# A change to a kernel

A Trainium2 kernel in Tile. Each change is traced through the code before it is run; then its result is given, and at the end why.

## The inputs

From the reference program:

~~~python
D_MODEL = 2048
BATCH = 1
SEQ = 512
DEPTH = 1
DEC_BATCH = 8
DEC_SEQ = 1
PAST_LEN = 2048
PAGE_SIZE = 128
N_META = 16
HEAD_DIM = 64
N_Q_HEADS = 16
N_KV_HEADS = 4
Q_PER_KV = N_Q_HEADS // N_KV_HEADS
ATTN_WIDTH = N_Q_HEADS * HEAD_DIM
KV_WIDTH = N_KV_HEADS * HEAD_DIM
WINDOW = 128
BLOCK = 128
ROPE_THETA = 10000.0
SSM_WIDTH = D_MODEL // 2
SSM_GROUP = 16
N_SSM_GROUPS = SSM_WIDTH // SSM_GROUP
SSM_STATE = 64
EPS = 1e-6
Q_END = ATTN_WIDTH
K_END = Q_END + KV_WIDTH
V_END = K_END + KV_WIDTH
ZA_END = V_END + ATTN_WIDTH
U_END = ZA_END + SSM_WIDTH
ZS_END = U_END + SSM_WIDTH
GA_END = ZS_END + D_MODEL
IN_WIDTH = GA_END + D_MODEL
IN_SPLITS = (Q_END, K_END, V_END, ZA_END, U_END, ZS_END, GA_END)
kernel_name = "hybrid_swa_sink_s5_meta_decode_step"
~~~

The reference program's inputs, by name, type and shape:

~~~text
x_prompt: float32 [1, 512, 2048]
x_sample: float32 [8, 1, 2048]
cache_win_k: float32 [1, 8, 128, 4, 64]
cache_win_v: float32 [1, 8, 128, 4, 64]
cache_meta_k: float32 [1, 8, 16, 4, 64]
cache_meta_v: float32 [1, 8, 16, 4, 64]
state_ssm_re: float32 [1, 8, 64, 64]
state_ssm_im: float32 [1, 8, 64, 64]
meta_tokens: float32 [16, 2048]
norm_gain: float32 [1, 2048]
w_in: float32 [1, 2048, 8704]
q_norm_gain: float32 [1, 64]
k_norm_gain: float32 [1, 64]
sinks: float32 [1, 16]
a_re: float32 [1, 64, 64]
a_im: float32 [1, 64, 64]
log_dt: float32 [1, 64]
b_re: float32 [1, 64, 64, 16]
b_im: float32 [1, 64, 64, 16]
c_re: float32 [1, 64, 16, 64]
c_im: float32 [1, 64, 16, 64]
d_skip: float32 [1, 1024]
w_glu: float32 [1, 1024, 1024]
b_glu: float32 [1, 1024]
w_attn_out: float32 [1, 1024, 2048]
w_ssm_out: float32 [1, 1024, 2048]
w_out: float32 [1, 2048, 2048]
~~~

## The kernel

This version passes the check below. Parts that the changes do not touch are left out, as marked.

~~~python
import math
from contextlib import ExitStack
import numpy as np
import concourse.bass as bass
import concourse.tile as tile
from concourse import mybir
F32 = mybir.dt.float32
F32R = mybir.dt.float32r
I32 = mybir.dt.int32
AF = mybir.ActivationFunctionType
ALU = mybir.AluOpType
AX = mybir.AxisListType
P = 128
L = 66
NB = 2
NC = 132
CH = 268
def bc(ap, axis, n):
    a = ap.unsqueeze(axis)
    s = list(a.shape)
    s[axis] = n
    return a.to_broadcast(s)
class Mostly:
    def __init__(self, a, b):
        self.a, self.b = a, b
    def __getattr__(self, name):
        return getattr(self.a if name in ("tensor_tensor", "tensor_scalar", "tensor_copy", "memset") else self.b, name)
def acc_exp(v, pool, out, x, n):
    c = pool.tile([P, n], F32, name="ex_c")
    k = pool.tile([P, n], F32, name="ex_k")
    r = pool.tile([P, n], F32, name="ex_r")
    q = pool.tile([P, n], F32, name="ex_q")
    ki = pool.tile([P, n], I32, name="ex_i")
# ... lines 34 to 46 left out
def cmul(v, pool, out, a, br, bi, sh, tag):
    n = int(np.prod(sh))
    pat = {1: "p (r a) -> p r a", 2: "p (r a b) -> p r a b"}[len(sh)]
    kw = dict(zip("ab", sh))
    t1 = pool.tile([P, 2 * n], F32, name=tag + "1").rearrange(pat, r=2, **kw)
    t2 = pool.tile([P, 2 * n], F32, name=tag + "2").rearrange(pat, r=2, **kw)
    v.tensor_tensor(out=t1, in0=a, in1=bc(br, 1, 2), op=ALU.mult)
    v.tensor_tensor(out=t2, in0=a, in1=bc(bi, 1, 2), op=ALU.mult)
    v.tensor_tensor(out=out[:, 0], in0=t1[:, 0], in1=t2[:, 1], op=ALU.subtract)
    v.tensor_tensor(out=out[:, 1], in0=t1[:, 1], in1=t2[:, 0], op=ALU.add)
KEPT = (("prm", (3, 32)), ("lam", (2, 32)), ("lamp", (2, 4, 32)), ("Fk", (8, 32)), ("nF", (2, 32)), ("r4", (32,)),
        ("T6", (2, 32, 6)), ("T11", (2, 32, 11)), ("car", (2, 32)))
NKEPT = sum(int(np.prod(s)) for _, s in KEPT)
def shaped(ap, sh):
    n = "abc"[:len(sh)]
    return ap if len(sh) == 1 else ap.rearrange(f"p ({' '.join(n)}) -> p {' '.join(n)}", **dict(zip(n, sh)))
class Places:
    def __init__(self, flats, spots):
        self.free, self.spots, self.at = [[f, 0] for f in flats], dict(spots), {}
    def take(self, n):
        for f in self.free:
            if f[1] + n <= f[0].shape[1]:
                f[1] += n
                return f[0][:, f[1] - n:f[1]]
        raise ValueError("no place")
    def tile(self, shape, dt, name=None):
        n = int(np.prod(shape[1:]))
        if name not in self.at:
            spot = self.spots.get(name)
            if spot:
                base, o = spot
                if base not in self.at:
                    self.at[base] = self.take(self.spots[base, "size"])
                self.at[name] = self.at[base][:, o:]
            else:
                self.at[name] = self.take(n)
        t = self.at[name][:, 0:n]
        return shaped(t if dt == F32 else t.bitcast(dt), shape[1:])
# ... lines 85 to 98 left out
def kept(ap):
    r, o = {}, 0
    for nm, sh in KEPT:
        n = int(np.prod(sh))
        r[nm] = shaped(ap[:, o:o + n], sh)
        o += n
    r["Fre"], r["nFre"], r["nFim"] = r["Fk"][:, 0], r["nF"][:, 0], r["nF"][:, 1]
    return r
def ssm_prep(nc, K, tmp, psum, dram, R, ident, a_prm, later):
# ... lines 108 to 110 left out
    are, aim, ldt = prm[:, 0], prm[:, 1], prm[:, 2]
    dt = tmp.tile([P, 32], F32, name="dt")
    acc_exp(v, tmp, dt, ldt, 32)
    yield 3.0
    x = tmp.tile([P, 32], F32, name="xr")
    v.tensor_tensor(out=x, in0=are, in1=dt, op=ALU.mult)
    rho = tmp.tile([P, 32], F32, name="rho")
    acc_exp(v, tmp, rho, x, 32)
    th = tmp.tile([P, 32], F32, name="th")
# ... lines 120 to 122 left out
    n = tmp.tile([P, 2, 32], F32, name="sc_n")
    k = tmp.tile([P, 2, 32], F32, name="sc_k")
    r = tmp.tile([P, 2, 32], F32, name="sc_r")
    s = tmp.tile([P, 2, 32], F32, name="sc_s")
    q = tmp.tile([P, 2, 32], F32, name="sc_q")
# ... lines 128 to 149 left out
    e1 = tmp.tile([P, 2, 32], F32, name="e1")
# ... lines 151 to 154 left out
    g = tmp.tile([P, 2, 32], F32, name="f_g")
    m2 = tmp.tile([P, 32], F32, name="f_m")
    t = tmp.tile([P, 32], F32, name="f_t")
# ... lines 158 to 163 left out
    naim = tmp.tile([P, 32], F32, name="f_n")
    v.tensor_scalar(out=naim, in0=aim, scalar1=-1.0, scalar2=None, op0=ALU.mult)
    Fq = tmp.tile([P, 2, 32], F32, name="f_q")
# ... lines 167 to 180 left out
    ft = psum.tile([P, 512], F32, name="tr")
    fts = tmp.tile([P, 2, P], F32, name="fts")
# ... lines 183 to 189 left out
    FD = dram.tile([8, 32, P], F32, name="FD")
# ... lines 191 to 197 left out
    def norm(z, sh, tag):
        nn = int(np.prod(sh))
        a = tmp.tile([P, 2 * nn], F32, name=tag + "a").rearrange("p (r a) -> p r a", r=2)
        zz = z.rearrange("p r a b -> p r (a b)") if len(sh) == 2 else z
        v.tensor_tensor(out=a, in0=zz, in1=zz, op=ALU.mult)
        v.tensor_tensor(out=a[:, 0], in0=a[:, 0], in1=a[:, 1], op=ALU.add)
        v.tensor_scalar(out=a[:, 0], in0=a[:, 0], scalar1=-0.5, scalar2=1.5, op0=ALU.mult, op1=ALU.add)
        v.tensor_tensor(out=zz, in0=zz, in1=bc(a[:, 0], 1, 2), op=ALU.mult)
    def powers(tab, z, cnt, tag):
# ... lines 207 to 209 left out
        for i in range(3):
            nz = tmp.tile([P, 2, 32], F32, name=f"{tag}z{i}")
# ... lines 212 to 226 left out
    for n in ("z2", "z4"):
        nz = tmp.tile([P, 2, 32], F32, name=n)
# ... lines 229 to 231 left out
    Z = tmp.tile([P, 2, 32], F32, name="Z")
    cmul(v, tmp, Z, zs[2], zs[1][:, 0], zs[1][:, 1], (32,), "c32_")
    Zs = yield from powers(T11, Z, 11, "zb")
    c = tmp.tile([P, 2, 32], F32, name="zc")
    c2 = tmp.tile([P, 2, 32], F32, name="zc2")
# ... lines 237 to 242 left out
def ssm_states(nc, cst, pool, R, a_h0):
    v = nc.vector
    A0, N0 = (cst.tile([P, 32, 2, 8], F32, name=n) for n in ("A0", "N0"))
    nc.sync.dma_start(out=A0, in_=a_h0)
    R["A0"], R["N0"] = A0, N0
    R["sst"] = cst.tile([P, 32, 2, 8], F32, name="sst")
    R["pst"] = cst.tile([P, 32, 2], F32, name="pst")
# ... lines 250 to 253 left out
    t1, t2 = (pool.tile([P, 2, 512], F32, name=n, bufs=1)[:, 0].rearrange("p (a r s) -> p a r s", a=32, r=2) for n in ("rt1", "rt2"))
# ... lines 255 to 260 left out
def ssm_consts(nc, pool, dram, R, D, ub, a_bT, a_bN, a_cT, e32, d_skip, later, free):
    v = nc.vector
    ps = slice(4 * ub, 4 * ub + 4)
    f4 = pool.tile([P, 2, 512], F32, name="f4", bufs=1)
# ... lines 265 to 267 left out
    bN = pool.tile([P, 4, 2, 32], F32, name="bN", bufs=1)
    nc.sync.dma_start(out=bN, in_=a_bN[:, ps])
    c = pool.tile([P, 4, 2, 32], F32, name="c", bufs=1)
# ... lines 271 to 273 left out
    t1 = pool.tile([P, 4, 2, 4, 32], F32, name="ct1", bufs=1)
    t2 = pool.tile([P, 4, 2, 4, 32], F32, name="ct2", bufs=1)
    s1 = pool.tile([P, 4, 2, 32], F32, name="s1", bufs=1)
    s2 = pool.tile([P, 4, 2, 32], F32, name="s2", bufs=1)
    bb = pool.tile([P, 4, 2, 32], F32, name="bb", bufs=1)
    def times(dst, src, x):
        nc.scalar.activation(out=dst, in_=src, func=AF.Copy, scale=x)
# ... lines 281 to 296 left out
    B = pool.tile([P, 2, 512], F32, name="B")
    nc.sync.dma_start(out=B, in_=a_bT[ub])
    CL = pool.tile([P, 4, 2, 5, 32], F32, name="CL")
# ... lines 300 to 302 left out
    r1 = pool.tile([P, 2, 512], F32, name="rt1", bufs=1)
    r2 = pool.tile([P, 2, 512], F32, name="rt2", bufs=1)
# ... lines 305 to 326 left out
    k0 = pool.tile([P, P], F32, name="k0", bufs=1)
    nc.scalar.copy(out=k0[:, 32:P], in_=kp[:, 32:P])
    v.scalar_tensor_tensor(out=k0[:, 0:32], in0=e32, scalar=d_skip[:, ub:ub + 1], in1=kp[:, 0:32], op0=ALU.mult, op1=ALU.add)
    kD = dram.tile([P, P], F32, name="kD4", bufs=2)
# ... lines 331 to 334 left out
    tab = pool.tile([P, 2, 4, L], F32, name="tab")
    x = R["T11"][:, :, ps]
    y = R["T6"][:, :, ps]
    t1 = pool.tile([P, 4, 11, 6], F32, name="rt1", bufs=1)
    t2 = pool.tile([P, 4, 11, 6], F32, name="rt2", bufs=1)
    tv = tab.rearrange("p r a (i j) -> p r a i j", j=6)
    def outer(dst, i, j):
        v.tensor_tensor(out=dst, in0=bc(x[:, i], 3, 6), in1=bc(y[:, j], 2, 11), op=ALU.mult)
# ... lines 343 to 357 left out
def ssm_load(nc, U, uD):
    src = uD.rearrange("(a q) c -> q a c", a=4)
    for r in range(4):
        s, c = divmod(r, 2)
        rows, o = U[32 * r:32 * r + 32], c * CH
        nc.gpsimd.dma_start(out=rows[:, :, 12:8 + NC], in_=src[:, :, o + 8 + 128 * s:o + 136 + 128 * s])
        nc.gpsimd.dma_start(out=rows[:, :, 8:12], in_=src[:, :, o + 4 * s:o + 4 * s + 4])
    for rows, k in ((U[0:32], 0), (U[96:128], 8 + NC)):
        for c in range(2):
            nc.gpsimd.dma_start(out=rows[:, :, k + 4 * c:k + 4 * c + 4], in_=src[:, :, c * CH + 264:c * CH + CH])
def ssm_block(nc, pool, R, D, ub, y_out, later):
    v = nc.vector
    U, T = R["U"][ub % 2], R["T"][ub % 2]
    w = pool.tile([P, NB, 4, 2, L], F32, name="w", bufs=1)
    H = R["H"]
# ... lines 373 to 377 left out
    def place(h, i, e):
        if (h, i) == (1, 0):
            return bu[2][:, 140 * e:140 * e + 140]
        return bu[e][:, 280:420] if h else bu[i][:, 140 * e:140 * e + 140]
# ... lines 382 to 385 left out
                    nc.tensor.matmul(place(h, i, e), lhsT=D["B"][:, i, 2 * h + e], rhs=U[:, 2 * h + e, 8:16 + NC],
                                     start=True, stop=True)
    yield 0.0
    yield None
    for h in range(2):
        p1 = pool.tile([P, 2, 2, NB, L], F32, name="p1", tag="rt1", bufs=1)
        p2 = pool.tile([P, 2, 2, NB, L], F32, name="p2", tag="rt2", bufs=1)
# ... lines 393 to 408 left out
    for n in range(NB):
        if n:
            g = w[:, n - 1, :, :, L - 1]
            k1 = pool.tile([P, 4, 2], F32, name="k1", bufs=1)
            k2 = pool.tile([P, 4, 2], F32, name="k2", bufs=1)
# ... lines 414 to 422 left out
    for n in range(NB):
        t1 = pool.tile([P, 4, 2, L], F32, name="rt1", bufs=1)
        t2 = pool.tile([P, 4, 2, L], F32, name="rt2", bufs=1)
# ... lines 426 to 445 left out
    ga = pool.tile([P, 4, 140], F32, name="g", bufs=1)
# ... lines 447 to 464 left out
NEG = -1.0e30
def rsqrt_dve(nc, pool, out, v_, shape, tag, end="t", iters=3):
    v = nc.vector
    t = pool.tile(shape, F32, name=tag + end)
    oi, vi = out.bitcast(I32), v_.bitcast(I32)
    v.tensor_scalar(out=oi, in0=vi, scalar1=1, scalar2=None, op0=ALU.arith_shift_right)
    v.tensor_scalar(out=oi, in0=oi, scalar1=-1.0, scalar2=1597463007.0, op0=ALU.mult, op1=ALU.add)
    for _ in range(iters):
        v.tensor_tensor(out=t, in0=v_, in1=out, op=ALU.mult)
        v.scalar_tensor_tensor(out=t, in0=t, scalar=-0.5, in1=out, op0=ALU.mult, op1=ALU.mult)
        v.scalar_tensor_tensor(out=out, in0=t, scalar=1.5, in1=out, op0=ALU.add, op1=ALU.mult)
def sample_heads(nc, pool, dram, smc, idn, raw, rk, rq, ps, later):
    v = nc.vector
    x, sw, rb = (pool.tile([P, 12, 8], F32, name=n, bufs=1) for n in ("x12", "s12", "r12"))
    qs, kvs = (pool.tile([P, n, 8], F32, name=nm, bufs=1) for nm, n in (("qs", 8), ("kvs", 4)))
# ... lines 480 to 508 left out
    qt = pool.tile([64, P], F32, name="qt", bufs=1)
    kt = pool.tile([32, P], F32, name="kt", bufs=1)
    nc.scalar.copy(out=qt, in_=ps[0:64, 0:128])
    nc.scalar.copy(out=kt, in_=ps[0:32, 128:256])
    qD = dram.tile([8, 8, P], F32, name="qD")
    kD = dram.tile([2, 8, 2, P], F32, name="kD")
# ... lines 515 to 520 left out
class Attn:
    def __init__(self, nc, pool, psum, dram, C, oT, gates, raw, rk, rq, later):
        self.nc, self.pool, self.psum, self.dram, self.C, self.oT = nc, pool, psum, dram, C, oT
        self.KH = [pool.tile([P, 4, 144], F32R, name=f"KH{i}", bufs=1) for i in range(4)]
        self.KL = [pool.tile([P, 4, 144], F32R, name=f"KL{i}", bufs=1) for i in range(4)]
        self.VV = pool.tile([P, 4, 256], F32, name="V", bufs=1)
        self.V = [self.VV[:, i] for i in range(4)]
        self.Vm = pool.tile([P, 256], F32, name="Vm", bufs=1)
        self.pm = pool.tile([P, 4, P], F32, name="pm", bufs=1)
# ... lines 530 to 533 left out
        self.held, self.later = None, later
    def load(self, i, W, row):
        nc, pool = self.nc, self.pool
        cs = slice(CH - W, CH)
        sb = pool.tile([P, 2, W], F32, name="sb")
        nc.sync.dma_start(out=sb, in_=self.raw[i][:, :, cs])
        sw = pool.tile([P, 2, W], F32, name="sw")
# ... lines 541 to 543 left out
        rb = pool.tile([P, 2 * W], F32, name="rb")
# ... lines 545 to 547 left out
    def load_q(self, kv):
        self.pre = [self.load(4 + n, 260, lambda h: self.rq[2 * n + h]) for n in (2 * kv, 2 * kv + 1)]
# ... lines 550 to 568 left out
    def keys(self, k_out):
# ... lines 570 to 572 left out
        for e in range(2):
            sb = yield from self.rope(rows[e], CH, self.C["kg"], self.C["kgs"])
            nc.sync.dma_start(out=k_out[e], in_=sb)
            for h in range(2):
                kv, own = 2 * e + h, slice(64 * h, 64 * h + 64)
                M = bc(sb[own, :, 0:8], 1, 4)
                def tm(t, part):
                    a = t[part]
                    b = a[:, :, 16:144].rearrange("p b (c s i) -> p c b s i", c=2, s=2)
                    return (b[:, 0], b[:, 1], a[:, :, 0:16].rearrange("p b (c i) -> p b c i", c=2))
                T = [sb[own, c, 8:264].rearrange("p (s b i) -> p b s i", s=2, b=4) for c in range(2)]
                KH, KL = self.KH[kv], self.KL[kv]
# ... lines 585 to 592 left out
    def values(self, e):
        nc, pool = self.nc, self.pool
        sb = pool.tile([P, 2, CH], F32, name="sv")
        nc.sync.dma_start(out=sb, in_=self.raw[2 + e])
        yield None
        vb = pool.tile([P, 4, P], F32, name="vb", tag=("po", "pp")[e], bufs=1)
# ... lines 599 to 601 left out
        mt = pool.tile([P, 4, 2, 8], F32, name="mt", bufs=1)
# ... lines 603 to 605 left out
        with self.later():
            ps, pm = (self.psum.tile([P, 512], F32, name=n) for n in ("tr", "wg"))
# ... lines 608 to 614 left out
    def queries(self, kv):
        nc, v = self.nc, self.nc.vector
        for j in range(2):
            sb = yield from self.rope(self.pre[j], 260, self.C["qg"], self.C["qgs"], True)
            for h in range(2):
                q = self.pool.tile([P, 4, P], F32R, name=f"QT{2 * j + h}", bufs=1)
# ... lines 621 to 627 left out
    def scores(self, kv, b):
        nc, pool, v, C = self.nc, self.pool, self.nc.vector, self.C
        KH = self.KH[kv].rearrange("p b k -> p (b k)")
        KL = self.KL[kv].rearrange("p b k -> p (b k)")
        k0 = 144 * (b - 1) + 16 if b else 0
        S = pool.tile([P, 4, 145], F32, name="S")
        nc.gpsimd.tensor_copy(out=S[:, :, 144], in_=C["sink"][:, 4 * kv:4 * kv + 4])
        for j in range(2):
            ps = self.psum.tile([P, 2, 512], F32, name="aux")
# ... lines 637 to 646 left out
    def softmax(self, kv, S):
        nc, pool, v, C = self.nc, self.pool, self.nc.vector, self.C
        m = pool.tile([P, 4], F32, name="m")
        v.tensor_reduce(out=m, in_=S, axis=AX.X, op=ALU.max)
        v.tensor_scalar(out=m, in0=m, scalar1=-0.125, scalar2=None, op0=ALU.mult)
        den = pool.tile([P, 4], F32, name="den")
# ... lines 653 to 656 left out
        Pn = pool.tile([P, 4, P], F32, name="Pn", bufs=1)
        Pm = pool.tile([P, 4, 16], F32, name="Pm", bufs=1)
# ... lines 659 to 662 left out
    def turn(self, kv, b, Pn, Pm):
        nc, pool, v, C = self.nc, self.pool, self.nc.vector, self.C
        ps, pv = (self.psum.tile([P, 512], F32, name=n) for n in ("tr", "wg"))
# ... lines 666 to 668 left out
        po = pool.tile([P, 4, P], F32, name="po", bufs=1)
# ... lines 670 to 674 left out
        if b:
            pp = pool.tile([P, 4, P], F32, name="pp", bufs=1)
# ... lines 677 to 679 left out
    def weigh(self, kv, b, pv, parts):
        nc = self.nc
        for i, (V, pr) in enumerate(parts):
            for e in range(2):
                nc.tensor.matmul(pv[64 * e:64 * e + 64, 0:256], lhsT=V, rhs=pr[:, e::2],
                                 start=(i == 0), stop=(i == len(parts) - 1))
        for x in range(2):
            o, g = (t[:, :, 0:256].rearrange("p c (s b i) -> p b c s i", s=2, b=4)[:, b]
                    for t in (self.oT[:, 2 * kv + x], self.zr[:, x]))
            nc.vector.tensor_tensor(out=o, in0=pv[:, 128 * x:128 * x + 128].rearrange("p (c s i) -> p c s i", c=2, s=2),
                                    in1=g, op=ALU.mult)
    def gate(self, kv):
        self.zr = self.pool.tile([P, 2, 2, 260], F32, name="zr", bufs=1)
        self.nc.sync.dma_start(out=self.zr.rearrange("p x c w -> p x (c w)"),
                               in_=self.gates[2 * kv:2 * kv + 2].rearrange("x p w -> p x w"))
    def blocks(self, kv, last):
        for b in range(4):
# ... lines 697 to 699 left out
            with self.later():
                S = self.scores(kv, b)
# ... lines 702 to 710 left out
            if b == 0:
                self.gate(kv)
                ks = slice(64 * kv, 64 * kv + 64)
                dv = self.pool.tile([P, 3, 64], F32, name="dV", bufs=1)
# ... lines 715 to 720 left out
            with self.later():
                parts = self.turn(*self.held, *self.P)
            yield 0.8
            yield None
            with self.later():
                self.weigh(*self.held, *parts)
    def sample(self, qD, kD, a_sink, a_kc, a_vc):
        nc, pool, v = self.nc, self.pool, self.nc.vector
        qv, vn = (pool.tile([P, 64], F32, name=n, bufs=1) for n in ("qv", "vn"))
        sk = pool.tile([P, 1], F32, name="sk", bufs=1)
        nc.gpsimd.dma_start(out=qv, in_=qD.rearrange("s b (e d) -> (s b e) d", e=2))
        nc.gpsimd.dma_start(out=sk, in_=a_sink)
        for r in range(4):
            nc.gpsimd.dma_start(out=vn[r::4], in_=kD[1].rearrange("s b (e d) -> (s b e) d", e=2))
        NK, CK = 144, 9
        s = pool.tile([P, NK], F32, name="ssc", bufs=1)
        new = kD[0].rearrange("s b (e d) -> (s b e) d", e=2)
        for c in range(16):
            t = pool.tile([P, CK, 64], F32, name="cache")
            n = CK if c < 15 else CK - 1
            nc.gpsimd.dma_start(out=t[:, 0:n], in_=a_kc[:, c * CK:c * CK + n])
            if n < CK:
                for r in range(4):
                    nc.gpsimd.dma_start(out=t[r::4, n], in_=new)
            v.tensor_tensor(out=t, in0=t, in1=bc(qv, 1, CK), op=ALU.mult)
            v.tensor_reduce(out=s[:, c * CK:(c + 1) * CK], in_=t, axis=AX.X, op=ALU.add)
            yield 1.5
        m = pool.tile([P, 4], F32, name="m")
        v.tensor_reduce(out=m[:, 0:1], in_=s, axis=AX.X, op=ALU.max)
        v.scalar_tensor_tensor(out=m[:, 0:1], in0=m[:, 0:1], scalar=0.125, in1=sk, op0=ALU.mult, op1=ALU.max)
        v.tensor_scalar(out=m[:, 1:2], in0=m[:, 0:1], scalar1=-1.0, scalar2=None, op0=ALU.mult)
        nc.scalar.activation(out=s, in_=s, func=AF.Exp, bias=m[:, 1:2], scale=0.125, accum_out=m[:, 2:3])
        nc.scalar.activation(out=m[:, 3:4], in_=sk, func=AF.Exp, bias=m[:, 1:2])
        v.tensor_tensor(out=m[:, 2:3], in0=m[:, 2:3], in1=m[:, 3:4], op=ALU.add)
        v.reciprocal(out=m[:, 2:3], in_=m[:, 2:3])
        v.tensor_scalar(out=s, in0=s, scalar1=m[:, 2:3], scalar2=None, op0=ALU.mult)
        o = pool.tile([P, 2, 64], F32, name="o_s", bufs=1)
        for c in range(16):
            t = pool.tile([P, 4, NK - 1], F32, name="cache")
            self.after = nc.gpsimd.dma_start(out=t, in_=a_vc[:, 4 * c:4 * c + 4]).ins
            v.tensor_tensor(out=t, in0=t, in1=bc(s[:, 0:NK - 1], 1, 4), op=ALU.mult)
            v.tensor_reduce(out=o[:, 0, 4 * c:4 * c + 4], in_=t, axis=AX.X, op=ALU.add)
            yield 1.5
        v.scalar_tensor_tensor(out=o[:, 0], in0=vn, scalar=s[:, NK - 1:NK], in1=o[:, 0], op0=ALU.mult, op1=ALU.add)
        v.tensor_copy(out=o[:, 1], in_=o[:, 0])
        yield None
        zs = pool.tile([P, 8, 2, 4], F32, name="zs", tag="qv", bufs=1)
        for c in range(2):
            nc.gpsimd.dma_start(out=zs[:, :, c], in_=self.gates[:, :, 260 * c + 256:260 * c + 260].rearrange("b p w -> p b w"))
        ps = self.psum.tile([P, 2, 512], F32, name="aux")
        with self.later():
            nc.tensor.transpose(out=ps[:, 0, 0:128], in_=o.rearrange("p a d -> p (a d)"), identity=self.C["idn"])
        for e in range(2):
            part = slice(64 * e, 64 * e + 64)
            src = ps[part, 0, 0:128].rearrange("p (c j b e) -> p e b c j", c=2, j=4, e=2)[:, e]
            for c in range(2):
                v.scalar_tensor_tensor(out=self.oT[part, :, c, 256:260], in0=src[:, :, c], scalar=4.0, in1=zs[part, :, c],
                                       op0=ALU.mult, op1=ALU.mult)
        yield 0.0
NUNIT = 176
BUDGET = 5.8
GBUDGET = 0.4
BUDGET2, BUDGET3, BUDGET4 = 5.2, 2.8, 4.2
HIGH = 4000
ATTC = (("kg", 1), ("kgs", 1), ("qg", 1), ("qgs", 1), ("mown", P), ("mprev", P), ("bd64", 4), ("sink", 16))
NXR = 10
NWARM = 9
NA, NQ = 4, 13
XORDER = list(range(16, 24)) + list(range(16)) + list(range(32, 40)) + list(range(24, 32)) + list(range(40, 48))
ORDER1 = [(k, 0) for k in "xuhuhuhhuhhuhhuhhuhhu"]
for _k in "hu":
    for _n, _i in enumerate([i for i, o in enumerate(ORDER1) if o[0] == _k]):
        ORDER1[_i] = (_k, _n)
class Background:
    def __init__(self, tc, lanes=3):
        self.tc, self.after = tc, ()
        self.lanes = [[] for _ in range(lanes)]
        self.credit, self.fair, self.cap = 0.0, True, 3.0
    def add(self, gen, lane=0):
        self.lanes[lane].append(gen)
    def step(self, budget):
        self.credit = min(self.credit, self.cap) + budget
        ways = list(self.lanes)
        while any(ways) and self.credit > 0:
            for q in ways if self.fair else ways[:1]:
                if not q or self.credit <= 0:
                    continue
                try:
                    with ExitStack() as st:
                        for ins in self.after:
                            st.enter_context(self.tc.issue_after(ins))
                        cost = next(q[0])
                except StopIteration:
                    q.pop(0)
                    continue
                if cost is None:
                    ways = [w for w in ways if w is not q]
                    break
                self.credit -= cost
            ways = [w for w in ways if w]
    def drain(self):
        while any(self.lanes):
            self.step(1e6)
        self.credit = 0.0
class Stream:
    def __init__(self, tc, nc, pool, w, ahead=2):
        self.tc, self.nc, self.pool, self.w, self.ahead = tc, nc, pool, w, ahead
        self.made, self.i, self.parts, self.limit = 0, 0, {}, NUNIT
    def tiles(self, i, pool=None):
        raw = (pool or self.pool).tile([P, 8, P], F32, name="raw", bufs=3)
        hi = (pool or self.pool).tile([P, 8, P], F32R, name="whi", bufs=3)
        lo = (pool or self.pool).tile([P, 8, P], F32R, name="wlo", bufs=3)
        self.parts[i] = (hi, lo)
        return raw, hi, lo
    def piece(self, i, t, ks):
        nc = self.nc
        raw, hi, lo = (a[:, ks] for a in t)
        nc.sync.dma_start(out=raw, in_=self.w[i][:, ks])
        nc.scalar.copy(out=hi, in_=raw)
        self.dve = nc.vector.tensor_tensor(out=lo, in0=raw, in1=hi.bitcast(F32), op=ALU.subtract).ins
    def make(self, i):
        with self.tc.high_priority(offset=HIGH):
            self.piece(i, self.tiles(i), slice(0, 8))
    def fill(self, n):
        while self.made < min(self.limit, self.i + n):
            self.make(self.made)
            self.made += 1
    def get(self, ahead=None):
        self.fill(1 + (self.ahead if ahead is None else ahead))
        self.i += 1
        return self.parts.pop(self.i - 1)
class Quads:
    LOADS = (0, 1, 2, None, 3, None, None)
    SUMS = ((), (), ((1, 2),), ((1, 0), (2, 0)), ((1, 3),), (), ())
    SRC = (0, 1, 1, 1, 1, 3, 2)
    def __init__(self, tc, nc, w, first, n, pool, more_raw, more_parts):
        self.tc, self.nc, self.w, self.first, self.n, self.pool = tc, nc, w, first, n, pool
        self.more, self.fourth, self.mr, self.mp = None, None, more_raw, more_parts
        self.loaded, self.made, self.i = 0, 0, 0
        self.raw, self.parts = {}, {}
    def load(self, upto):
        while self.loaded < min(upto, 4 * self.n):
# ... lines 863 to 868 left out
            t = pool.tile([P, 8, P], F32, name="raw", bufs=bufs)
# ... lines 870 to 873 left out
    def make(self, r):
# ... lines 875 to 881 left out
        pool, bufs = (self.pool, 3) if r % (3 + self.mp) < 3 else (self.more, self.mp)
        hi = pool.tile([P, 8, P], F32R, name="whi", bufs=bufs)
        lo = pool.tile([P, 8, P], F32R, name="wlo", bufs=bufs)
        with self.tc.high_priority(offset=HIGH):
# ... lines 886 to 891 left out
    def upto(self, n):
        while self.made < min(7 * self.n, n):
            self.make(self.made)
            self.made += 1
    def get(self, ahead=3):
        self.upto(self.i + 1 + ahead)
        self.i += 1
        return self.parts.pop(self.i - 1)
def trunk(tc, A, O):
    nc = tc.nc
    v = nc.vector
    PS, DR = bass.MemoryType.PSUM, bass.MemoryType.DRAM
    st = ExitStack()
    ent = st.enter_context
    cst = ent(tc.tile_pool(name="cst", bufs=1))
    wp = ent(tc.tile_pool(name="wp", bufs=2))
    ev = ent(tc.tile_pool(name="ev", bufs=2))
    dram = ent(tc.tile_pool(name="dram", bufs=1, space=DR))
    auxc, mmc = (tc.tile_pool(name=n, bufs=b, space=PS) for n, b in (("auxp", 1), ("mmp", 2)))
    aux, mmp = auxc.__enter__(), mmc.__enter__()
    bg = Background(tc)
    bud = [BUDGET]
    ws = Stream(tc, nc, wp, A["w"])
    def const(name, pool=cst, dt=F32, bufs=None):
        t = pool.tile(list(A[name].shape), dt, name="k_" + name, bufs=bufs)
        nc.sync.dma_start(out=t, in_=A[name])
        return t
    R_ = cst.tile([P, 2, CH], F32, name="R")
    at = att = oT = orp = None
    gD = dram.tile([48, P, 520], F32, name="gD")
    yD = dram.tile([8, P, 520], F32, name="yD")
    warm = cst.tile([P, 1], F32, name="warm")
    nc.gpsimd.memset(warm, 0.0)
    nc.scalar.activation(out=warm, in_=warm, func=AF.Tanh)
    xn = tc.tile_pool(name="xn", bufs=1)
    xp = xn.__enter__()
    xh, xl = (xp.tile([P, 8, 3, CH], F32R, name=n) for n in ("xh", "xl"))
    quarter = {}
    def quarters():
        for t, n in ((xh, "xhq"), (xl, "xlq")):
            quarter[id(t)] = xp.tile([P, 8, CH], F32R, name=n)
    quarters()
    def xk(t, kt, c, w0):
        if (kt % 2, c) == (0, 1):
            return quarter[id(t)][:, kt // 2, w0:CH]
        return t[:, kt // 2, (0, 1 + c)[kt % 2], w0:CH]
# ... lines 938 to 953 left out
    def mm(n, hi_of, lo_of, w0, budget=None, after=None, pool=None, name=None):
        ps = pool.tile([P, 2, 512], F32, name=name) if pool else mmp.tile([P, 2, 512], F32, name="mm")
        W = CH - w0
# ... lines 957 to 971 left out
    def mm_x(w0, **kw):
        return mm(2, lambda k, c: xk(xh, k, c, w0), lambda k, c: xk(xl, k, c, w0), w0, **kw)
    def flat(t):
        return t.rearrange("p c w -> p (c w)")
    def halves(t):
        return t.rearrange("p (c w) -> p c w", c=2)
    nx = 0
    def xblock(**kw):
        nonlocal nx
        i, nx = XORDER[nx], nx + 1
        ps = mm_x(8, **kw)
        with tc.high_priority(offset=HIGH):
            evac(i, ps)
    def evac(i, ps, z=None):
        z = z or ev.tile([P, 2, 260], F32, name="z")
        v.tensor_tensor(out=z, in0=ps, in1=R_[:, :, 8:CH], op=ALU.mult)
        if not 16 <= i < 32:
            nc.scalar.activation(out=z, in_=z, func=AF.Tanh, scale=0.5)
        else:
            t = ev.tile([P, 2, 260], F32, name="t")
            nc.scalar.activation(out=t, in_=z, func=AF.Tanh, scale=0.5)
            v.scalar_tensor_tensor(out=z, in0=t, scalar=1.0, in1=z, op0=ALU.add, op1=ALU.mult)
        nc.sync.dma_start(out=gD[i], in_=flat(z))
    with tc.tile_pool(name="xld", bufs=2, side="right") as xld:
        ones = xld.tile([P, P], F32, name="ones", bufs=1)
        v.memset(ones, 1.0)
        wt = aux.tile([P, 512], F32, name="tr")
        for _ in range(NWARM):
            nc.tensor.matmul(wt[:, 0:P], lhsT=ones, rhs=ones, start=True, stop=True)
        acc = xld.tile([P, 2, CH], F32, name="acc", bufs=1)
        def square(kt):
            sq = acc if kt == 0 else xld.tile([P, 2, CH], F32, name="xsq")
            nc.scalar.activation(out=sq, in_=xrs[kt], func=AF.Square)
            if kt:
                v.tensor_tensor(out=acc, in0=acc, in1=sq, op=ALU.add)
        def keep(i, ps):
            t = xld.tile([P, 2, CH], F32, name="xr", bufs=NXR)
            with tc.high_priority(offset=HIGH):
                nc.scalar.copy(out=t[:, :, 0:260], in_=ps)
            early.append((i, t[:, :, 0:260]))
        xrs, early = [], []
        NB0 = 3
        ps3 = [aux.tile([P, 2, 512], F32, name="aux")] + [mmp.tile([P, 2, 512], F32, name="mm") for _ in range(2)]
        gain = cst.tile([P, 16], F32, name="gain")
        pieces = {0: 1, 1: 1, 2: 2, 4: 4, 8: 4, 12: 4}
        for kt in range(16):
            xr = xld.tile([P, 2, CH], F32, name="xr", bufs=NXR)
# ... lines 1019 to 1044 left out
        rp = [aux.tile([P, 512], F32, name=n) for n in ("tr", "wg")]
        toks = [(i, 128 * i, min(128, 2 * CH - 128 * i)) for i in range(5)]
        var = xld.tile([P, 5], F32, name="var", bufs=1)
        rt = xld.tile([P, 5], F32, name="rt", bufs=1)
# ... lines 1049 to 1056 left out
        for i, t0, n in toks:
            dg = xld.tile([P, P], F32, name="dg")
# ... lines 1059 to 1064 left out
        for i, t in early:
            evac(XORDER[i], t)
        nx = NB0 + 2
    C = {"idn": idn}
    e32, dsk, bglu, smc = const("e32"), const("dsk"), const("bglu"), const("smc")
    sp, Ds = None, {}
    ready, done, uDs = -1, 0, {}
    def ssm_sets():
        nonlocal ready
        for ub in range(8):
            Ds[ub] = {}
            yield from ssm_consts(nc, sp, dram, S, Ds[ub], ub, A["bT"], A["bN"], A["cT"], e32, dsk,
                                  lambda: tc.issue_after(bg.last), lambda: ub - 2 not in Ds)
            ready = ub
    def load_u():
        for ub in sorted(uDs):
            if ub < done + 2:
                ssm_load(nc, S["U"][ub % 2], uDs.pop(ub))
    def ssm(ub):
        nonlocal done
        while ready < ub:
            yield None
        yield from ssm_block(nc, sp, S, Ds[ub], ub, yD[ub], lambda: tc.issue_after(bg.last))
        del Ds[ub]
        done = ub + 1
        load_u()
    rawD = dram.tile([12, P, 2, CH], F32, name="rawD")
    skD, rkD = (dram.tile([4, 2 * CH], F32, name=n) for n in ("skD", "rkD"))
    sqD, rqD = (dram.tile([16, 520], F32, name=n) for n in ("sqD", "rqD"))
    C["sel"] = const("sel")
    sqs = []
    def heads(i):
        W = CH if i < 4 else 260
        ps = mm_x(CH - W)
        sb = ev.tile([P, 2, W], F32, name="z")
        with tc.high_priority(offset=HIGH):
# ... lines 1101 to 1105 left out
        sq = ev.tile([P, 2, W], F32, name="t")
        nc.scalar.activation(out=sq, in_=sb, func=AF.Square)
        sqs.append(sq)
        if i % 2:
            if "ax" not in S:
                S["ax"] = aux.tile([P, 2, 512], F32, name="aux")
# ... lines 1112 to 1117 left out
            ss = ev.tile([P, W], F32, name="z")
# ... lines 1119 to 1123 left out
    def head_norms():
        for src, dst, p, n in ((skD, rkD, 67, 32), (sqD, rqD, P, 65)):
            r1 = ev.tile([p, n], F32, name="z")
            r2 = ev.tile([p, n], F32, name="z")
            flat2 = lambda t: t.rearrange("a b -> (a b)").rearrange("(p n) -> p n", n=n)
            nc.sync.dma_start(out=r1, in_=flat2(src))
            v.tensor_scalar(out=r1, in0=r1, scalar1=1.0 / 64, scalar2=1e-6, op0=ALU.mult, op1=ALU.add)
            rsqrt_dve(nc, ev, r2, r1, [p, n], "t", "")
            nc.sync.dma_start(out=flat2(dst), in_=r2)
    smp = []
    def samples():
        smp.extend((yield from sample_heads(nc, sp, dram, smc, C["idn"], rawD, rkD, rqD, S["ax"][:, 1, P:],
                                            lambda: tc.issue_after(bg.last))))
    def product(bank, W, x, first, ps=range(8)):
        for p in ps:
            for (wt, e, f, l) in ((W[0], 0, True, False), (W[0], 1, False, False), (W[1], 0, False, True)):
                m = nc.tensor.matmul(bank, lhsT=wt[:, p], rhs=x(p, e), start=first and f and p == 0,
                                     stop=l and p == 7, skip_group_check=not first and len(ps) == 8)
        bg.last = m.ins
    def quad(qs, x, banks, y, done, late=False, step=lambda: None):
# ... lines 1144 to 1146 left out
        def keep3(n):
            with tc.high_priority(offset=HIGH):
                nc.scalar.activation(out=kept[n][0], in_=first[n][0], func=AF.Copy, scale=kept[n][1])
        W = [qs.get() for n in range(4)] if late else []
# ... lines 1151 to 1167 left out
        with tc.high_priority(offset=HIGH):
# ... lines 1169 to 1173 left out
        with tc.high_priority(offset=HIGH):
# ... lines 1175 to 1178 left out
        with tc.high_priority(offset=HIGH):
# ... lines 1180 to 1182 left out
    tauc = tc.tile_pool(name="tau", bufs=1, side="right")
    tau = tauc.__enter__()
    tbc = tc.tile_pool(name="tb", bufs=1, side="right")
    tb = tbc.__enter__()
    tt = [tau.tile([P, 2, 4, 260], F32R, name=f"tau{p}") for p in range(8)]
    def taus():
        xgs = []
        def load(p):
            if p < 8:
                xgs.append(tb.tile([P, 2, 2, CH], F32, name="xg", bufs=4))
                nc.sync.dma_start(out=xgs[p], in_=A["x"][:, 2 * p:2 * p + 2])
        for p in range(3):
            load(p)
        yield 0.0
        for p in range(8):
            load(p + 3)
            xg = xgs[p]
            for k in range(2):
                nc.scalar.activation(out=xg[:, k], in_=xg[:, k], func=AF.Copy, scale=gain[:, 2 * p + k:2 * p + k + 1])
            T = tb.tile([P, 4, 260], F32, name="T", bufs=2)
            b = xg.rearrange("p k c w -> p (k c) w")[:, :, 8:CH]
            v.tensor_tensor(out=T[:, 0:3:2], in0=b[:, 0:4:3], in1=bc(b[:, 1], 1, 2), op=ALU.subtract)
            v.scalar_tensor_tensor(out=T[:, 1], in0=T[:, 0], scalar=-1.0, in1=b[:, 3], op0=ALU.mult, op1=ALU.subtract)
            v.tensor_tensor(out=T[:, 3], in0=T[:, 1], in1=b[:, 2], op=ALU.add)
            nc.scalar.copy(out=tt[p][:, 0], in_=T)
            yield 1.6
            v.tensor_tensor(out=tt[p][:, 1], in0=T, in1=tt[p][:, 0].bitcast(F32), op=ALU.subtract)
            yield 1.2
    bg.add(taus())
    qs = Quads(tc, nc, A["w"], ws.i + 2 * NA, NQ, wp, 3, 2)
    ws.limit = qs.first
    for i in range(NA):
        if i == NA - 1:
            bg.drain()
            tbc.__exit__(None, None, None)
            qrc = tc.tile_pool(name="qr", bufs=1, side="right")
            qs.more = qrc.__enter__()
            qs.load(3)
            xblock(after=lambda h: qs.upto(1 + h))
        else:
            xblock()
    mmc.__exit__(None, None, None)
    prc = tc.tile_pool(name="prf", bufs=1, space=PS)
    prp = prc.__enter__()
    def xpart(k, c):
        return lambda p, e: xk((xh, xl)[e], 2 * p + k, c, 8)
    xs = [xpart(0, 0), xpart(1, 0), xpart(1, 1)] + [lambda p, e, n=n: tt[p][:, e, n] for n in range(4)]
    S = {}
    flats = [xp.tile([P, 8 * CH], F32, name="work", tag=n) for n in ("xhq", "xlq")]
    bg.add(ssm_prep(nc, kept(flats[0][:, 0:NKEPT]), Places([flats[1], flats[0][:, NKEPT:]], spots()), aux, dram, S, C["idn"],
                    A["prm"], lambda: tc.issue_after(bg.last)))
    kD = dram.tile([P, NKEPT], F32, name="kept")
    def again():
        nc.sync.dma_start(out=kD, in_=flats[0][:, 0:NKEPT])
        quarters()
        raw = [qs.more.tile([P, 8, P], F32, name="raw", bufs=3).rearrange("p k n -> p (k n)") for _ in range(3)]
        raw = [raw[n // 3][:, CH * (n % 3):CH * (n % 3) + CH] for n in range(8)]
        for n, r in enumerate(raw):
            nc.sync.dma_start(out=r, in_=A["x"][:, 2 * n, 1])
        yield 0.0
        yield None
        for n, r in enumerate(raw):
            list(xkeep(2 * n, r, 1))
            yield 0.5
    for q in range(NQ):
        if q == NQ - 1:
            bg.drain()
        y = [ev.tile([P, 2, 260], F32, name="zt"[q % 2]) for n in range(2)]
        banks = {k: prp.tile([P, 512], F32, name=f"pr{(q + n) % 4}")[:, 0:260] for n, k in enumerate("bdca")}
        if q == 0:
            banks["b"] = aux.tile([P, 2, 512], F32, name="aux")[:, 0, 0:260]
        i0, nx, nst = nx, nx + 2, 0
        def step():
            nonlocal nst
            nst += 1
            if (q, nst) == (NQ - 1, 3):
                bg.add(again())
            bg.step(GBUDGET if q < NQ - 1 else 1.2)
            if q == NQ - 1:
                if nst == 1:
                    ws.i = ws.made = qs.first + 4 * NQ
                    ws.limit = NUNIT
                if nst > 4:
                    ws.fill(nst - 4)
        quad(qs, xs, [banks[k] for k in "abcd"], y, lambda n: evac(XORDER[i0 + n], y[n], y[n]), step=step)
    prc.__exit__(None, None, None)
    mmc = tc.tile_pool(name="mmp", bufs=2, space=PS)
    mmp = mmc.__enter__()
    qrc.__exit__(None, None, None)
    tauc.__exit__(None, None, None)
    bg.drain()
    scst = tc.tile_pool(name="scst", bufs=1, side="right")
    sc = scst.__enter__()
    kt_ = sc.tile([P, NKEPT], F32, name="kept")
    nc.sync.dma_start(out=kt_, in_=kD)
    S.update(kept(kt_))
    for n_, (kind, n) in enumerate(ORDER1):
        kw = {} if n_ else dict(pool=aux, name="aux")
        if kind == "x":
            xblock(**kw)
            continue
        if kind == "h":
            heads(n)
            if n == 11:
                head_norms()
                bg.add(samples(), lane=2)
            continue
        if sp is None:
            spool = tc.tile_pool(name="ssm", bufs=2, side="right")
            sp = spool.__enter__()
            S["T"] = [sp.tile([P, 4, P], F32, name="T") for _ in range(2)]
            S["U"] = [sp.tile([P, 4, 16 + NC], F32, name="U") for _ in range(2)]
            for T, U in zip(S["T"], S["U"]):
                for t in (T[32:64, :, 0:32], T[64:128, :, 0:64], T[96:128, :, 64:96], U[32:64, :, 0:8], U[64:128, :, 0:8],
                          U[0:64, :, 8 + NC:], U[64:96, :, 8 + NC:]):
                    nc.gpsimd.memset(t, 0.0)
            S["H"] = sp.tile([P, 4, 2, 9 + NC], F32, name="H", bufs=1)
            S["d0"] = [sp.tile([P, 8, L], F32, name="d0") for _ in range(2)]
            for t in (S["H"][:, :, :, 8], *(d[:, :, 0] for d in S["d0"])):
                nc.gpsimd.memset(t, 0.0)
            S["ax"] = S.get("ax") or aux.tile([P, 2, 512], F32, name="aux")
            S["bu"] = [aux.tile([P, 512], F32, name=n) for n in ("tr", "wg")] + [S["ax"][:, 0]]
            S["kp"] = S["ax"][:, 1, 0:P]
            bg.add(ssm_states(nc, sc, sp, S, A["h0"]), lane=1)
            bg.add(ssm_sets(), lane=1)
        ps = mm_x(0, **kw)
        uf = sp.tile([P, 2, CH], F32, name="uf", bufs=1)
        with tc.high_priority(offset=HIGH):
            v.tensor_tensor(out=uf, in0=ps, in1=R_, op=ALU.mult)
        uD = dram.tile([P, 2 * CH], F32, name="uD", bufs=8)
# ... lines 1313 to 1316 left out
    def attention():
# ... lines 1318 to 1324 left out
        orp = ent(tc.tile_pool(name="orp", bufs=1, side="right"))
        oT = orp.tile([P, 8, 2, 260], F32, name="oT")
        att = tc.tile_pool(name="att", bufs=2, side="right")
# ... lines 1328 to 1337 left out
        C["neg"] = ap.tile([P, 1], F32, name="neg", bufs=1)
# ... lines 1339 to 1357 left out
    bg.fair, bg.cap = False, 2.0
    bud[0] = BUDGET2
    bg.add(attention())
    def part(ts):
        return lambda k, c: ts[k][:, 260 * c:260 * c + 260]
    def pieces(t, n):
        return [t[:, i] for i in range(n)]
    def in_place(name, tags):
        return sum((pieces(xp.tile([P, n, 520], F32R, name=name + t[2:], tag=t), n) for t, n in zip(tags, (12, 4))), [])
    def split(src, hi, lo):
        nc.scalar.copy(out=hi, in_=src)
        v.tensor_tensor(out=lo, in0=src, in1=hi.bitcast(F32), op=ALU.subtract)
    def attended():
# ... lines 1371 to 1376 left out
        late = tc.tile_pool(name="late", bufs=1, side="right")
        a2 = late.__enter__().tile([P, 16, 520], F32R, name="A2")
# ... lines 1379 to 1383 left out
    late, parts = None, {}
    while nx < 47:
        xblock()
    ps = mmp.tile([P, 2, 512], F32, name="mm")
# ... lines 1388 to 1392 left out
    with tc.high_priority(offset=HIGH):
# ... lines 1394 to 1401 left out
    with tc.high_priority(offset=HIGH):
        evac(47, ps[:, :, 0:260])
    bud[0] = BUDGET3
    v.tensor_scalar(out=bglu, in0=bglu, scalar1=0.5, scalar2=None, op0=ALU.mult)
    Y2 = in_place("Y2", ("xh", "xhq"))
    for b in range(8):
        yr = ev.tile([P, 520], F32, name="t")
        zr = ev.tile([P, 520], F32, name="z")
# ... lines 1410 to 1413 left out
        with tc.high_priority(offset=HIGH):
            t = ev.tile([P, 2, 260], F32, name="t")
            nc.scalar.activation(out=t, in_=ps, func=AF.Tanh, scale=0.25, bias=bglu[:, b:b + 1])
            v.scalar_tensor_tensor(out=zr, in0=flat(t), scalar=1.0, in1=zr, op0=ALU.add, op1=ALU.mult)
            split(zr, Y2[b], Y2[8 + b])
    bud[0] = BUDGET4
    sD = dram.tile([16, P, 520], F32, name="sD")
    for i in range(16):
        gs = ev.tile([P, 2, 260], F32, name="t")
        nc.sync.dma_start(out=flat(gs), in_=gD[i])
        ps = mm(1, part(Y2), part(Y2[8:]), 8)
        with tc.high_priority(offset=HIGH):
            z = ev.tile([P, 2, 260], F32, name="z")
# ... lines 1427 to 1431 left out
    cbp = ent(tc.tile_pool(name="cbp", bufs=1))
    cb = []
    qs = Quads(tc, nc, A["w"], NUNIT, 8, wp, 4, 2)
    qs.fourth = ent(tc.tile_pool(name="fourth", bufs=1))
    for i in range(16):
        p = i // 2
        ga = ev.tile([P, 2, 260], F32, name="t")
        nc.sync.dma_start(out=flat(ga), in_=gD[32 + i])
        sd = ev.tile([P, 2, 260], F32, name="z")
        nc.sync.dma_start(out=flat(sd), in_=sD[i])
        if i % 2 == 0:
            T0 = cbp.tile([P, 4, 260], F32, name="T0")
# ... lines 1444 to 1448 left out
        with tc.high_priority(offset=HIGH):
# ... lines 1450 to 1453 left out
            c = (cbp if p else orp).tile([P, 2, 7, 260], F32R, name=f"cb{p}", tag=f"cb{p}" if p else "oT")
            cb.append(c)
            nc.scalar.copy(out=c[:, 0, 0:3], in_=T0[:, 0:3])
            T1 = cbp.tile([P, 4, 260], F32, name="T1")
# ... lines 1458 to 1464 left out
    qs.more = ent(tc.tile_pool(name="rwp", bufs=1, side="right"))
    mmc.__exit__(None, None, None)
    prc = tc.tile_pool(name="prp", bufs=1, space=PS)
    prp = prc.__enter__()
    for j in range(0, 16, 2):
        xr, y = [], []
        for n in range(2):
            xr.append(ev.tile([P, 2, 260], F32, name="t"))
            nc.sync.dma_start(out=xr[n], in_=A["x"][:, j + n, :, 8:CH])
            y.append(ev.tile([P, 2, 260], F32, name="z"))
        banks = {k: prp.tile([P, 512], F32, name=f"pr{(j // 2 + n) % 4}")[:, 0:260] for n, k in enumerate("bdca")}
        if j == 0:
            banks["b"] = aux.tile([P, 2, 512], F32, name="aux")[:, 0, 0:260]
        def done(n):
            v.scalar_tensor_tensor(out=y[n], in0=y[n], scalar=1.0 / 16, in1=xr[n], op0=ALU.mult, op1=ALU.add)
            nc.sync.dma_start(out=O["y"][j + n], in_=flat(y[n]))
# ... lines 1481 to 1484 left out
def _cols():
    import numpy as np
    halves = []
    for c in range(2):
        t = [np.arange(2 * s + c, 528, 4) for s in range(2)]
        halves += [t[0][:4], t[1][:4], t[0][4:], t[1][4:], np.arange(528 + 4 * c, 532 + 4 * c)]
    return np.concatenate(halves)
# ... lines 1492 to 1509 left out
def _layout(i):
# ... lines 1511 to 1514 left out
    X = np.concatenate([i["meta_tokens"], i["x_prompt"][0], i["x_sample"][:, 0]])
    h["x"] = cc(X[_cols()].T.reshape(16, P, 2, CH).transpose(1, 0, 2, 3))
    h["gain"] = cc(i["norm_gain"][0].reshape(16, P).T)
    def units(w, a, b):
        w = w[:, a:b]
        nk, nb = w.shape[0] // 1024, w.shape[1] // P
        return w.reshape(nk, 8, P, nb, P).transpose(3, 0, 2, 1, 4).reshape(nb * nk, P, 1024)
# ... lines 1522 to 1525 left out
    def quads(m):
        n = m.shape[1] // 256
        m = m.reshape(8, 2, P, n, 2, P).transpose(3, 4, 1, 2, 0, 5)
        return np.stack([m[:, 0, 0], m[:, 1, 1], m[:, 1, 0], m[:, 0, 1]], 1).reshape(4 * n, P, 1024)
    xw = np.concatenate([w[:, a:b] for a, b in ((6656, 8704), (3584, 4608), (1536, 2560), (4608, 6656))], 1)
    xw = xw.reshape(2048, 48, P)[:, XORDER]
    x = list(np.concatenate([gs, zs, za, ga]).reshape(48, 2, P, 1024)[XORDER])
    n0 = 5 + NA
    parts = [np.stack([x.pop(0) for _ in range(3)], 1).reshape(6, P, 1024)] + [x.pop(0) for _ in range(n0 - 3)]
    parts.append(quads(xw[:, n0:n0 + 2 * NQ].reshape(2048, 256 * NQ)))
    del x[:2 * NQ]
    heads = np.concatenate([k, va, q])
    for kind, n in ORDER1:
# ... lines 1539 to 1553 left out
    h["ssk"] = cc(np.tile(i["sinks"][0], 8)[:, None])
# ... lines 1555 to 1559 left out
    def st(a):
        return a[0].reshape(32, 2, 64).transpose(1, 2, 0).reshape(P, 32)
# ... lines 1562 to 1567 left out
    bN = np.zeros((2, 64, 32, 2, 2, 16), np.float32)
# ... lines 1569 to 1578 left out
_OUTS = {"y": (16, P, 520), "k": (2, P, 2, CH), "v": (2, P, 2, CH), "pst": (P, 32, 2), "sst": (P, 32, 2, 8),
# ... lines 1580 to 1599 left out
def kernel(**inputs):
# ... lines 1601 to 1604 left out
    A, O = {}, {}
    for k, a in arrays.items():
        A[k] = nc.dram_tensor("in_" + k, a.shape, mybir.dt.from_np(a.dtype), kind="ExternalInput").ap()
    for k, s in _OUTS.items():
        O[k] = nc.dram_tensor("out_" + k, s, F32, kind="ExternalOutput").ap()
# ... lines 1610 to 1614 left out
~~~

## The check

Each version is built for the chip and then run in the instruction-level simulator with its race detector on. The run must end, and the outputs must be finite and agree with the reference within bounds. A version can fail by a data race, a semaphore race, a deadlock, NaN or inf, wrong values, a read of memory that it has not written, or a refusal by the build. The simulator fills memory that was never written with NaN and refuses most reads of bytes that still belong to an earlier tile. Tile gives a tile its slot at its first write; tiles of one tag take their slots in the order in which the code first writes them, while other ready work may be reordered; a deadlock over slots is found when the kernel is built.

## Change 1, to the kernel above

~~~diff
--- before.py
+++ after.py
@@ -778,14 +778,14 @@
                                        op0=ALU.mult, op1=ALU.mult)
         yield 0.0
 NUNIT = 176
-BUDGET = 5.8
+BUDGET = 6.6
 GBUDGET = 0.4
-BUDGET2, BUDGET3, BUDGET4 = 5.2, 2.8, 4.2
+BUDGET2, BUDGET3, BUDGET4 = 6.4, 3.6, 5.0
 HIGH = 4000
 ATTC = (("kg", 1), ("kgs", 1), ("qg", 1), ("qgs", 1), ("mown", P), ("mprev", P), ("bd64", 4), ("sink", 16))
 NXR = 10
 NWARM = 9
-NA, NQ = 4, 13
+NA, NQ = 4, 15
 XORDER = list(range(16, 24)) + list(range(16)) + list(range(32, 40)) + list(range(24, 32)) + list(range(40, 48))
 ORDER1 = [(k, 0) for k in "xuhuhuhhuhhuhhuhhuhhu"]
 for _k in "hu":
~~~

### Trace

1. The diff, hunk by hunk.
- `BUDGET` 5.8 to 6.6: start value of `bud`, the credit for `bg.step` during the first x blocks and the `ORDER1` loop.
- `BUDGET2, BUDGET3, BUDGET4` 5.2, 2.8, 4.2 to 6.4, 3.6, 5.0: pace of `attention()` and the ssm lanes against the later matmul blocks.
- `NQ` 13 to 15: touches `Quads(..., NQ, ...)`, the `q` loop, banks `pr0` to `pr3`, `ev` tags `z` and `t`, `nx`, `ws.i`, `while nx < 47`, and `_layout`.

2. Count of x blocks. `nx = NB0 + 2` gives 5, and NA = 4 blocks bring it to 9. Each quad adds 2. Before: 9 + 26 = 35, then the one "x" of `ORDER1` gives 36, and `while nx < 47` runs 11 blocks, plus block 47. After: 9 + 30 = 39, then 40, and the loop runs 7 blocks. The largest index in the quads is `XORDER[38]`, inside 48.

3. Weight units. Does the stream still line up? `ORDER1` has 21 letters: 1 x, 8 u, 12 h. Each block takes 2 units. Before: 18 + 52 + 42 + 24 = 136; after: 18 + 60 + 42 + 16 = 136. The later 8 + 16 + 16 units give 176, which equals `NUNIT`. On the host, `xw[:, n0:n0 + 2 * NQ].reshape(2048, 256 * NQ)` and `del x[:2 * NQ]` follow NQ, and `ws.i = ws.made = qs.first + 4 * NQ` gives 18 + 60 = 78. The indices agree.

4. Quad loop by hand. q = 0: `y` tag z, `i0` = 9, bank b from `aux`. q = 7: tag t, `i0` = 23. q = 14: tag z, `i0` = 37, names `pr2, pr3, pr0, pr1`. The last q is even in both versions (12, 14), so the tag parity at the exit is kept.

5. Does `evac` ask for a third `t` tile while both `y` hold tag t? That happens only for `16 <= i < 32`. `XORDER` positions 0 to 7 hold 16 to 23, positions 8 to 23 hold 0 to 15, positions 24 to 31 hold 32 to 39, positions 32 to 39 hold 24 to 31, positions 40 to 47 hold 40 to 47.

6. Old version: q = 11 covers positions 31 and 32, and q = 12 covers 33 and 34. So with odd q = 11, `y[0]` has i = 39 and `y[1]` has i = 24. The passing code does ask for a `t` tile while `y` is on tag t, with `ev` at bufs=2. It resolves this way: `evac(39, y[0], y[0])` takes the plain Tanh branch and ends with `dma_start(out=gD[i], ...)`, which releases `y[0]`. The `t` tile of `evac(24, ...)` takes that slot. No cycle forms.

7. New version: q = 13 is odd, `i0` = 9 + 26 = 35, positions 35 and 36, i = 27 and 28. Both take the `else` branch, and both `y` are on tag t, which has two slots.
- `evac(27, y[0], y[0])` runs `t = ev.tile([P, 2, 260], F32, name="t")`, then `activation(out=t, in_=z, ...)`. This needs a slot while `y[0]` is live, since `scalar_tensor_tensor(out=z, in0=t, ..., in1=z)` and the DMA still use it.
- If `y[1]` is first written in code before `done(0)`, it holds the second slot. It is released only after `evac(28, ...)`, whose own `t` comes later in the tag's write order. The first `t` waits for `y[0]` or `y[1]`, `y[0]` waits for the first `t`, and `y[1]` waits for the second `t`. That is a cycle.
- If `y[1]` is first written after `done(0)`, the order is `y[0]`, t, `y[1]`, t, and each finds a freed slot.

8. Which order holds? The body of `quad` is partly left out, so the first writes of `y` are not printed. The printed lines show seven products per quad (`7 * self.n`) through four banks, with `keep3` saving early products by `activation(out=kept[n][0], in_=first[n][0], ...)`. `y` is the only SBUF space handed to `quad`, and `evac(..., y[n], y[n])` reads it already filled. Both outputs therefore probably hold partial sums before the first `done`. This supports the cyclic order without proving it.

9. q = 12 and q = 14 (i = 25, 26 and 29, 30) have `y` on tag z, so their `t` tiles have two slots to themselves.

10. Budgets. They move where generator steps are traced. `ssm` guards with `while ready < ub: yield None`, and `load_u` with `ub < done + 2`. Reads of `gD[16:24]` by the attention gates follow writes from positions 0 to 7. The start of `attention` and `attended` is left out. With four fewer blocks, whether attention is traced in time for its consumers cannot be formed from the printed lines. This risk lies after the quad loop.

11. Space. No tile shape depends on NQ or the budgets.

12. Weighing. The slot cycle on tag t at q = 13 is new, comes first in the program, does not depend on the schedule, and would be found at build. It rests on `y[1]` being written before `done(0)`, which is likely. A pacing fault in attention ranks second. The forecast is a deadlock.

Verdict before the run: it deadlocks (chance of passing: 14 in 100).

### Result

The version deadlocked.

~~~text
DeadlockException: Deadlock detected!
Tile t_4848 (needed by I-4849, InstActivation from kernel.py::992) is waiting for a slot of tag 't' (without tag= or offset=, a tile's tag is its name) of pool 'ev' (bufs=2); all of that tag's slots are held by t_4660, t_4661.
Tile B_6611 (needed by I-6612, InstDMACopy from kernel.py::298) is waiting for a slot of tag 'B' (without tag= or offset=, a tile's tag is its name) of pool 'ssm' (bufs=2); all of that tag's slots are held by B_5600, B_6108.
Tile z_5259 (needed by I-5260, InstTensorTensor from kernel.py::987) is waiting for a slot of tag 'z' (without tag= or offset=, a tile's tag is its name) of pool 'ev' (bufs=2); all of that tag's slots are held by z_4887, z_4888.
Tile f4_6256 (needed by I-6257, InstDMACopy from kernel.py::267) is waiting for a slot of tag 'f4' (without tag= or offset=, a tile's tag is its name) of pool 'ssm' (bufs=1); all of that tag's slots are held by f4_5732.
Tile bb_5771 (needed by I-6153, InstTensorTensor from kernel.py::311) is waiting for a slot of tag 'bb' (without tag= or offset=, a tile's tag is its name) of pool 'ssm' (bufs=1); all of that tag's slots are held by bb_5406.
Tile bN_6770 (needed by I-6771, InstDMACopy from kernel.py::269) is waiting for a slot of tag 'bN' (without tag= or offset=, a tile's tag is its name) of pool 'ssm' (bufs=1); all of that tag's slots are held by bN_6261.
Tile c_6772 (needed by I-6773, InstDMACopy from kernel.py::271) is waiting for a slot of tag 'c' (without tag= or offset=, a tile's tag is its name) of pool 'ssm' (bufs=1); all of that tag's slots are held by c_6263.
Tile s1_6299 (needed by I-6302, InstActivation from kernel.py::280) is waiting for a slot of tag 's1' (without tag= or offset=, a tile's tag is its name) of pool 'ssm' (bufs=1); all of that tag's slots are held by s1_5769.
[cut]
~~~

## Trying a fix

Step 7 found it. `t_4848` (line 992) fits the scratch of `evac(27)`; holders `t_4660`, `t_4661` fit q = 13's `y` pair. `z_4887`, `z_4888` are likely q = 14's `y`, stalled behind that scratch. The message is cut. Scratch belongs on the other tag.

~~~diff
--- before.py
+++ after.py
@@ -983,5 +983,5 @@
         with tc.high_priority(offset=HIGH):
             evac(i, ps)
-    def evac(i, ps, z=None):
+    def evac(i, ps, z=None, tag="t"):
         z = z or ev.tile([P, 2, 260], F32, name="z")
         v.tensor_tensor(out=z, in0=ps, in1=R_[:, :, 8:CH], op=ALU.mult)
@@ -989,5 +989,5 @@
             nc.scalar.activation(out=z, in_=z, func=AF.Tanh, scale=0.5)
         else:
-            t = ev.tile([P, 2, 260], F32, name="t")
+            t = ev.tile([P, 2, 260], F32, name="t", tag=tag)
             nc.scalar.activation(out=t, in_=z, func=AF.Tanh, scale=0.5)
             v.scalar_tensor_tensor(out=z, in0=t, scalar=1.0, in1=z, op0=ALU.add, op1=ALU.mult)
@@ -1265,5 +1265,5 @@
                 if nst > 4:
                     ws.fill(nst - 4)
-        quad(qs, xs, [banks[k] for k in "abcd"], y, lambda n: evac(XORDER[i0 + n], y[n], y[n]), step=step)
+        quad(qs, xs, [banks[k] for k in "abcd"], y, lambda n: evac(XORDER[i0 + n], y[n], y[n], "tz"[q % 2]), step=step)
     prc.__exit__(None, None, None)
     mmc = tc.tile_pool(name="mmp", bufs=2, space=PS)
~~~

At q = 13 the two scratch tiles take `z` slots, which q = 12's `y` release without needing anything of q = 13. Even quads keep scratch on `t`, and q = 11 moves one tile to `z`. No tile or byte is added. The message already shows waits in the `ssm` pool, likely downstream. The remaining risk is the pacing of `attention()` with four fewer blocks before block 47, which the deadlock hid. Chance of passing: 73 in 100.

The patched version passed the check.

The run confirms that q = 13 no longer stalls and that the new pacing of `attention()` passes this check; the patched version was not run on a chip. The patch cures the fault for the check and keeps every line of the change. It gives up some slot freedom on tag `z`: from q = 11 on, the scratch of odd quads shares that tag's two slots with the `y` of even ones.

## Why change 1 failed

The rule comes from the code and the message: `ev` has `bufs=2`, and a tile's tag is its name unless one is given, so no more than two tiles of tag `t` can be live at once, those of a callee such as `evac` included. In the passing kernel the last odd quad is q = 11, with 39 and 24: `evac` of 39 needs no `t`, and its store frees a slot for the one scratch tile of 24.

On a chip. The build stops while the instructions are being ordered, so no program exists and nothing reaches a chip.

The trace in hindsight. The forecast of the trace was right, and step 7 decided it. One statement in step 10 is false, without effect on the forecast: `_layout` orders the blocks `gs, zs, za, ga`, so `gD[16:24]` holds the state-space gate `zs`, and the attention gate `za` is `gD[24:32]`, written from positions 32 to 39 of `XORDER`, not 0 to 7. In step 8, `y` is not "the only SBUF space handed to `quad`": `xs` reads SBUF tiles too, though as inputs. That step inferred, past the left-out body of `quad`, that `y[1]` is written before `done(0)`; the message bears this out, since both slots are held when the activation needs `t`. The pacing fault in attention, ranked second, did not show: the patched version keeps the new budgets and `NQ` = 15, and it passes.

To carry over. When a loop count such as `NQ` grows, run the new trips through every tag chosen by parity and every branch chosen by index. Count the tiles of one tag that are live at once, callees included, against the `bufs` of that tag. A tile beyond that count only waits, as the scratch of q = 11 did in the passing kernel; it deadlocks where no holder can be released before that tile is written.
